# A change to a kernel

A Trainium2 kernel in Tile. Each change is traced through the code before it is run; then its result is given, and at the end why.

## The inputs

From the reference program:

~~~python
D_MODEL = 1024
BATCH = 1
SEQ = 2048
DEPTH = 1
DEC_BATCH = 1
DEC_SEQ = 64
PAST_LEN = 1024
CHUNK = 64
HEAD_DIM = 64
SB_WIDTH = D_MODEL // 2
SB_HEADS = SB_WIDTH // HEAD_DIM
POOL_WIDTH = D_MODEL // 4
POOL_WINDOWS = (2, 4, 8, 16)
POOL_GROUPS = len(POOL_WINDOWS)
POOL_GROUP_DIM = POOL_WIDTH // POOL_GROUPS
POOL_STATE = max(POOL_WINDOWS) - 1
XA_WIDTH = D_MODEL // 4
XA_HEADS = 4
XA_HEAD_DIM = XA_WIDTH // XA_HEADS
N_MEM = 256
MIX_WIDTH = SB_WIDTH + POOL_WIDTH + XA_WIDTH
IN_SIZES = (SB_WIDTH, SB_WIDTH, SB_WIDTH, SB_WIDTH, POOL_WIDTH, POOL_WIDTH, XA_WIDTH, XA_WIDTH)
IN_WIDTH = sum(IN_SIZES)
IN_SPLITS = tuple(int(i) for i in np.cumsum(IN_SIZES)[:-1])
Q_BLOCK = 128
EPS = 1e-6
kernel_name = "stick_breaking_pool_memory_hybrid_step"
_drawn_inputs = setup_inputs
def setup_inputs(seed: int = 0) -> dict:
    key = jax.random.key(seed)
    ks = jax.random.split(key, 17)
    def nrm(k, shape, s=1.0):
        return s * jax.random.normal(k, shape, jnp.float32)
    return {
        "x_prompt": nrm(ks[0], (BATCH, SEQ, D_MODEL)),
        "x_sample": nrm(ks[1], (DEC_BATCH, DEC_SEQ, D_MODEL)),
        "cache_sb_k": nrm(ks[2], (DEPTH, DEC_BATCH, PAST_LEN, SB_HEADS, HEAD_DIM)),
        "cache_sb_v": nrm(ks[3], (DEPTH, DEC_BATCH, PAST_LEN, SB_HEADS, HEAD_DIM)),
        "state_pool": nrm(ks[4], (DEPTH, DEC_BATCH, POOL_STATE, POOL_WIDTH)),
        "cache_mem_k": nrm(ks[5], (DEPTH, DEC_BATCH, N_MEM, XA_HEADS, XA_HEAD_DIM)),
        "cache_mem_v": nrm(ks[6], (DEPTH, DEC_BATCH, N_MEM, XA_HEADS, XA_HEAD_DIM)),
        "mem_prompt": nrm(ks[7], (BATCH, N_MEM, D_MODEL)),
        "g_norm": 1.0 + nrm(ks[8], (DEPTH, D_MODEL), 0.01),
        "w_in": nrm(ks[9], (DEPTH, D_MODEL, IN_WIDTH), D_MODEL ** -0.5),
        "pool_w": nrm(ks[10], (DEPTH, POOL_GROUPS, POOL_GROUP_DIM, POOL_GROUP_DIM), POOL_GROUP_DIM ** -0.5),
        "pool_scale": 1.0 + nrm(ks[11], (DEPTH, POOL_WIDTH), 0.1),
        "g_mem": 1.0 + nrm(ks[12], (DEPTH, D_MODEL), 0.01),
        "w_mem_kv": nrm(ks[13], (DEPTH, D_MODEL, 2 * XA_WIDTH), D_MODEL ** -0.5),
        "w_out": nrm(ks[14], (DEPTH, MIX_WIDTH, D_MODEL), MIX_WIDTH ** -0.5),
        "g_final": 1.0 + nrm(ks[15], (D_MODEL,), 0.01),
    }
def setup_inputs(seed=0):
    import zlib
    import numpy as np
    out = dict(_drawn_inputs(seed))
    spreads = {}
    factors = {'cache_sb_k': 5.24, 'state_pool': 3.14, 'g_norm': 5.838, 'g_mem': 5.747, 'g_final': 5.696}
    for name, (base, spread) in spreads.items():
        noise = np.random.default_rng([zlib.crc32(name.encode()), seed]).standard_normal(out[name].shape)
        drawn = base * np.exp(spread * noise) if base else spread * noise
        out[name] = __import__('jax').numpy.asarray(drawn.astype(out[name].dtype))
    for name, factor in factors.items():
        out[name] = (out[name] * factor).astype(out[name].dtype)
    return out
~~~

## The kernel

This version passes the check below.

~~~python
from contextlib import ExitStack
import concourse.bass as bass
import concourse.tile as tile
from concourse import mybir
from concourse.masks import make_identity
from concourse._compat import with_exitstack
F32 = mybir.dt.float32
F32R = mybir.dt.float32r
BF16 = mybir.dt.bfloat16
I32 = mybir.dt.int32
AF = mybir.ActivationFunctionType
ALU = mybir.AluOpType
AX = mybir.AxisListType
PSUM = bass.MemoryType.PSUM
DRAM = bass.MemoryType.DRAM
P = 128
D = 1024
T = 2048
TS = 64
PAST = 1024
NMEM = 256
KT = D // P
HIST = 15
WINDOWS = (2, 4, 8, 16)
EPS = 1e-6
NB = T // 512
UNIT = 256
NK = PAST + TS
NKB = PAST // P
Q0, K0, V0, G0, U0, GP0, QX0, GX0 = 0, 4, 8, 12, 16, 18, 20, 22
LO, HI = slice(0, 64), slice(64, P)
def f(ap):
    return ap.bitcast(F32)
@with_exitstack
def tile_hybrid_step(
    ctx: ExitStack,
    tc: tile.TileContext,
    x_prompt: bass.AP,
    x_sample: bass.AP,
    cache_sb_k: bass.AP,
    cache_sb_v: bass.AP,
    state_pool: bass.AP,
    cache_mem_k: bass.AP,
    cache_mem_v: bass.AP,
    mem_prompt: bass.AP,
    g_norm: bass.AP,
    w_in: bass.AP,
    pool_w: bass.AP,
    pool_scale: bass.AP,
    g_mem: bass.AP,
    w_mem_kv: bass.AP,
    w_out: bass.AP,
    g_final: bass.AP,
    y_prompt: bass.AP,
    y_sample: bass.AP,
    sb_k_prompt: bass.AP,
    sb_v_prompt: bass.AP,
    pool_prompt: bass.AP,
    mem_k_prompt: bass.AP,
    mem_v_prompt: bass.AP,
    sb_k_sample: bass.AP,
    sb_v_sample: bass.AP,
    pool_sample: bass.AP,
):
    nc = tc.nc
    V, A, G, PE = nc.vector, nc.scalar, nc.gpsimd, nc.tensor
    dma, store = nc.sync.dma_start, nc.gpsimd.dma_start
    x_rows = x_prompt[0]
    xs_rows = x_sample[0]
    win = w_in[0]
    wout = w_out[0]
    wmem = w_mem_kv[0]
    k_new = sb_k_prompt[0, 0].rearrange("t h d -> t (h d)")
    v_new = sb_v_prompt[0, 0].rearrange("t h d -> t (h d)")
    ks_new = sb_k_sample[0, 0].rearrange("t h d -> t (h d)")
    vs_new = sb_v_sample[0, 0].rearrange("t h d -> t (h d)")
    mk_new = mem_k_prompt[0, 0].rearrange("t h d -> t (h d)")
    mv_new = mem_v_prompt[0, 0].rearrange("t h d -> t (h d)")
    const = ctx.enter_context(tc.tile_pool(name="const", bufs=1))
    dram = ctx.enter_context(tc.tile_pool(name="dram", bufs=1, space=DRAM))
    stat = ctx.enter_context(tc.tile_pool(name="stat", bufs=4))
    edge = const.tile([P, 512], F32, name="edge")
    ident = edge[:, 384:]
    make_identity(nc, ident)
    G.memset(edge[:, :384], 0.0)
    k_d = [dram.tile([P, NB, 2, 512], F32, name=f"k_d{p}") for p in range(4)]
    q_d = [dram.tile([P, NB, 2, 512], F32, name=f"q_d{p}") for p in range(4)]
    qx_d = [dram.tile([P, 2, T], F32, name=f"qx_d{p}") for p in range(2)]
    dv_d = [dram.tile([P, NB, 4, P], F32, name=f"dv_d{p}") for p in range(4)]
    vt_d = [dram.tile([P, T], F32, name=f"vt_d{p}") for p in range(4)]
    sg_d = [dram.tile([P, T], F32, name=f"sg_d{p}") for p in range(6)]
    wo_d = [dram.tile([P, 2, D], F32, name=f"wo_d{c}") for c in range(8)]
    mix_d = [dram.tile([P, 8, 512], F32, name=f"mix_d{n}") for n in range(NB)]
    mix_s = const.tile([P, 8, TS], F32, name="mix_s")
    zs = const.tile([P, 24, TS], F32, name="zs")
    eps = const.tile([P, 1], F32, name="eps")
    V.memset(eps, EPS)
    def inverse_rms(total, n):
        v = stat.tile([P, n], F32, name="nr_v")
        V.tensor_scalar(v, total, 1.0 / D, EPS, ALU.mult, ALU.add)
        half = stat.tile([P, n], I32, name="nr_half")
        V.tensor_single_scalar(half, v.bitcast(I32), 1, op=ALU.logical_shift_right)
        y = stat.tile([P, n], F32, name="nr_y")
        V.tensor_scalar(y.bitcast(I32), half, -1.0, float(0x5F3759DF), ALU.mult, ALU.add)
        t = stat.tile([P, n], F32, name="nr_t")
        for _ in range(3):
            V.scalar_tensor_tensor(t, y, -0.5, v, ALU.mult, ALU.mult)
            V.tensor_tensor(t, t, y, ALU.mult)
            V.scalar_tensor_tensor(y, t, 1.5, y, ALU.add, ALU.mult)
        return y
    def root_of(total, n):
        root = stat.tile([P, n], F32, name="nr_root")
        A.activation(root, total, AF.Sqrt, bias=eps, scale=1.0 / D)
        v = stat.tile([P, n], F32, name="nr_v")
        V.tensor_scalar(v, total, 1.0 / D, EPS, ALU.mult, ALU.add)
        y = stat.tile([P, n], F32, name="nr_y")
        V.reciprocal(y, root)
        t = stat.tile([P, n], F32, name="nr_t")
        V.scalar_tensor_tensor(t, y, -0.5, v, ALU.mult, ALU.mult)
        V.tensor_tensor(t, t, y, ALU.mult)
        V.scalar_tensor_tensor(y, t, 1.5, y, ALU.add, ALU.mult)
        return y
    def softmax(s, rows, out):
        n = s.shape[1]
        m = stat.tile([P, 2], F32, name="sm_m")
        V.tensor_reduce(m[:rows, :n], s, AX.X, ALU.max)
        V.tensor_scalar(m[:rows, :n], m[:rows, :n], -1.0, None, ALU.mult)
        z = stat.tile([P, 2], F32, name="sm_z")
        for j in range(n):
            A.activation(
                out[:, j], s[:, j], AF.Exp, bias=m[:rows, j : j + 1], accum_out=z[:rows, j : j + 1]
            )
        zi = stat.tile([P, 2], F32, name="sm_zi")
        V.reciprocal(zi[:rows, :n], z[:rows, :n])
        for j in range(n):
            V.tensor_scalar(out[:, j], out[:, j], zi[:rows, j : j + 1], None, ALU.mult)
    def join(av, out, odd):
        own, other = (HI, LO) if odd else (LO, HI)
        A.copy(out[own], av[other])
        V.tensor_tensor(out[own], av[own], out[own], ALU.add)
    TURN = 3
    class Block:
        def __init__(self, a, j):
            self.a, self.j = a, j
            p, room = a["p"], a["room"]
            self.K = room("K").rearrange("p (a t) -> p a t", a=2)
            dma(f(self.K), k_d[p][:, j])
            self.V = f(room("V")).rearrange("p (b d) -> p b d", b=4)
            dma(self.V, dv_d[p][:, j])
            self.diag = j == a["s"]
            self.later, a["c"] = a["c"], [None] * 4
        def weigh(self, i):
            a, K, room = self.a, self.K, self.a["room"]
            n = P * (i + 1) if self.diag else 512
            w = max(n, 256)
            at = slice(P * i, P * i + P)
            z = room("z")
            for part, keys in ((0, 0), (0, 1), (1, 0)):
                for h, rows in enumerate((LO, HI)):
                    PE.matmul(
                        z[:, h, :w], a["q"][rows, part, at], K[rows, keys, :w],
                        start=(part == keys == 0), stop=(part == 1),
                    )
            c = room("c").rearrange("p (h t) -> p h t", h=2)
            A.activation(c[:, :, :n], z[:, :, :n], AF.Sigmoid, scale=-1.0)
            for h in range(2):
                cc = c[:, h, :n][:, ::-1]
                if self.diag:
                    V.tensor_tensor_scan(cc, cc, edge[:, 512 - n :][:, ::-1], 0.0, ALU.mult, ALU.max)
                else:
                    V.tensor_tensor_scan(cc, cc, cc, self.later[i][:, h, 0:1], ALU.mult, ALU.bypass)
            a["c"][i] = c
        def turn(self, kb, between):
            room = self.a["room"]
            i0 = kb if self.diag else 0
            turned = []
            for h in range(2):
                pt = room("pt").rearrange("p (i q) -> p i q", i=4)
                for i in range(i0, 4):
                    PE.transpose(pt[:, i], self.cs[i][:, h, kb * P : kb * P + P], ident)
                w = room("w").rearrange("p (i q) -> p i q", i=4)
                A.copy(w[:, i0:], pt[:, i0:])
                turned.append(w)
            between()
            return kb, i0, turned
        def gather(self, kb, i0, turned):
            a, j = self.a, self.j
            room, p, s = a["room"], a["p"], a["s"]
            if self.diag and kb == 0:
                a["av"] = room("av")
            for h, rows in enumerate((LO, HI)):
                PE.matmul(
                    a["av"][rows, i0 * P :], self.V[:, kb, rows], turned[h][:, i0:],
                    start=(self.diag and kb == 0), stop=(j == 0 and kb == 3),
                )
            if j == 0 and kb == 0:
                cols = slice(512 * s, 512 * s + 512)
                a["vt"], a["sg"] = room("vt"), room("sg")
                dma(a["vt"], vt_d[p][:, cols])
                dma(a["sg"], sg_d[p][:, cols])
            if j == 0 and kb == 3:
                o = room("o")
                V.tensor_tensor(o, a["av"], a["vt"], ALU.add)
                G.tensor_tensor(o, o, a["sg"], ALU.mult)
                store(mix_d[s][:, p], o)
    class Stream:
        def __init__(self, more):
            self.halves, self.pieces, self.credit = [], [], 0.0
            self.rate, self.more = 0.0, more
        def step(self, block, g):
            t = len(self.halves)
            self.halves.append((block, g))
            self.credit += self.rate
            self.run(self.credit - 2.0)
            turned = []
            b, old = self.halves[t - TURN] if t >= TURN else (None, 0)
            if b is not None:
                turned = [b.turn(2 * old + k, lambda: self.run(1.0)) for k in range(2)]
            if block is not None:
                for i in (2 * g, 2 * g + 1):
                    block.weigh(i)
                if g == 1:
                    block.cs = block.a["c"]
            for what in turned:
                b.gather(*what)
            self.credit = min(self.credit, 6.0)
        def run(self, n):
            n = min(n, self.credit)
            while n >= 1.0 and self.piece():
                n -= 1.0
                self.credit -= 1.0
        def piece(self):
            if not self.pieces:
                self.pieces += self.more()
            if self.pieces:
                thunk = self.pieces.pop(0)
                if thunk is not None:
                    thunk()
                    return True
            return False
        def finish(self):
            for _ in range(TURN):
                self.step(None, 0)
        def attention(self, s, room, before):
            t = 0
            for p in range(4):
                q = room("q").rearrange("p (a t) -> p a t", a=2)
                dma(f(q), q_d[p][:, s])
                a = dict(s=s, p=p, q=q, c=None, room=room)
                for j in range(s, -1, -1):
                    block = Block(a, j)
                    for g in range(2):
                        before(t)
                        self.step(block, g)
                        t += 1
    class Slots:
        def __init__(self):
            self.now, self.work = 0, []
        def after(self, delay, thunk):
            self.work.append((self.now + delay, thunk))
        def tick(self):
            self.now += 1
            for entry in [w for w in self.work if w[0] <= self.now]:
                self.work.remove(entry)
                entry[1]()
        def finish(self):
            while self.work:
                self.tick()
    rings = {}
    slots, ROWS, XSLOTS = Slots(), 2, (1, 7, 13, 16, 17, 20)
    hpool = ctx.enter_context(tc.tile_pool(name="hpool", bufs=1))
    wpool = ctx.enter_context(tc.tile_pool(name="wpool", bufs=2))
    ps_acc = ctx.enter_context(tc.tile_pool(name="ps_acc", bufs=2, space=PSUM))
    ps_t = ctx.enter_context(tc.tile_pool(name="ps_t", bufs=2, space=PSUM))
    last_scope = ctx.enter_context(ExitStack())
    ps_x = last_scope.enter_context(tc.tile_pool(name="ps_x", bufs=1, space=PSUM))
    ps_last = last_scope.enter_context(tc.tile_pool(name="ps_last", bufs=1, space=PSUM))
    sizes = [512, 512, 512, 512 + TS]
    hh = [hpool.tile([P, KT, sizes[n]], F32R, tag=f"hh{n}", name=f"hh{n}") for n in range(NB)]
    hl = [hpool.tile([P, KT, sizes[n]], F32R, tag=f"hl{n}", name=f"hl{n}") for n in range(NB - 1)]
    mscope = ctx.enter_context(ExitStack())
    mpool = mscope.enter_context(tc.tile_pool(name="mpool", bufs=1))
    mks = [mpool.tile([P, NMEM], F32R, name=f"mks{h}") for h in range(4)]
    mvs = [mpool.tile([P, 2, 4, 64], F32R, name=f"mvs{p}") for p in range(2)]
    scope = mscope.enter_context(ExitStack())
    norm = scope.enter_context(tc.tile_pool(name="norm", bufs=2))
    st = st0 = scope.enter_context(tc.tile_pool(name="st0", bufs=2))
    def normed(rows, n, gains, name, then=None):
        xts = [norm.tile([P, D], F32, tag="xt", name=f"xt_{name}{i}", bufs=4) for i in range(len(rows))]
        total = stat.tile([P, 2], F32, name="total")
        if n < P:
            V.memset(total, 1.0)
        for i, (xt, src) in enumerate(zip(xts, rows)):
            dma(xt[:n], src)
            if then:
                then()
            sq = ps_last.tile([P, D], F32, tag="acc3", name=f"sq_{name}")
            A.activation(sq[:n], xt[:n], AF.Square, accum_out=total[:n, i : i + 1])
        m = len(rows)
        r = root_of(total[:, :m], m)
        for i, xt in enumerate(xts):
            V.scalar_tensor_tensor(xt[:n], xt[:n], r[:n, i : i + 1], gains[:n], ALU.mult, ALU.mult)
        return xts
    def to_columns(xt, n, hi, lo, at, half):
        pt = ps_t.tile([P, 4, P], F32, tag="pt", name="pt_x")
        for j in range(4):
            k = 4 * half + j
            PE.transpose(pt[:, j, :n], xt[:n, k * P : (k + 1) * P], ident[:n, :n])
        h, l = (t[:, 4 * half : 4 * half + 4, at : at + n] for t in (hi, lo))
        A.copy(h, pt[:, :, :n])
        V.tensor_tensor(l, pt[:, :, :n], f(h), ALU.subtract)
    order = [QX0, QX0 + 1, GX0, GX0 + 1, U0, GP0, U0 + 1, GP0 + 1]
    order += [c0 + p for c0 in (K0, V0, Q0) for p in range(4)] + [G0, G0 + 1]
    loaded = {}
    def load_ahead():
        if order:
            c = order.pop(0)
            loaded[c] = split_weights(win[:, c * P : (c + 1) * P].rearrange("(k p) m -> p k m", p=P), wpool)
    def chunk_of(c):
        while c not in loaded:
            load_ahead()
        return loaded.pop(c)
    def split_weights(src, pool):
        wr = wpool.tile([P, KT, P], F32, tag="wr", name="wr", bufs=1)
        dma(wr, src)
        return split(wr, pool)
    def split(wr, pool):
        wh = pool.tile([P, KT, P], F32R, tag="wh", name="wh")
        wl = pool.tile([P, KT, P], F32R, tag="wl", name="wl")
        V.tensor_copy(wh, wr)
        for ks, e in ((slice(0, 4), V), (slice(4, 8), G if st is st0 else V)):
            e.tensor_tensor(wl[:, ks], wr[:, ks], f(wh[:, ks]), ALU.subtract)
        return wh, wl
    def multiply(out, w, hi, lo, k):
        wh, wl = w
        PE.matmul(out, wh[:, k], hi, start=(k == 0), stop=False)
        PE.matmul(out, wh[:, k], lo, start=False, stop=False)
        PE.matmul(out, wl[:, k], hi, start=False, stop=(k == KT - 1))
    def projection(w, n, chunk):
        if n < NB - 1:
            acc = rings["acc"][0].rearrange("p (a b) -> p a b", a=2) if rings else ps_acc.tile([P, 2, 256], F32, tag="acc", name="acc")
            parts = [(acc.rearrange("p a b -> p (a b)"), slice(0, 512))]
        else:
            acc = ps_last.tile([P, 2, 512], F32, tag="acc3", name="acc3")
            parts = [(acc[:, 0, :256], slice(0, 256)), (acc[:, 1, : 256 + TS], slice(256, 512 + TS))]
        def piece(k):
            for out, cols in parts:
                multiply(out, w, hh[n][:, k, cols], hl[n][:, k, cols], k)
            if k == KT - 1 and n == NB - 1:
                A.copy(zs[:, chunk], acc[:, 1, 256 : 256 + TS])
            return acc[:, :, :256]
        return [lambda k=k: piece(k) for k in range(KT)]
    def project(w, n, chunk):
        for piece in projection(w, n, chunk):
            acc = piece()
            slots.tick()
        return acc
    def halves(t):
        return t.rearrange("p (a b) -> p a b", a=2)
    def rows_of(src, out, n_tiles):
        pt = ps_t.tile([P, 4, P], F32, tag="pt", name="pt_r")
        for j in range(n_tiles):
            PE.transpose(pt[:, j], src[:, j * P : (j + 1) * P], ident)
        rt = st.tile([P, n_tiles, P], F32, tag="rt", name="rt", bufs=1)
        A.copy(rt[:, :n_tiles], pt[:, :n_tiles])
        store(out.rearrange("(j p) c -> p j c", p=P), rt[:, :n_tiles])
        return rt
    def split_values(rt, vv, n):
        r4 = rt[:, :n].rearrange("p n (h d) -> p n h d", h=2)
        V.tensor_copy(vv[:, :n, 0::3], r4)
        G.tensor_tensor(vv[:, :n, 1:3], r4, f(vv[:, :n, 0::3]), ALU.subtract)
    scratch = hpool.tile([P, KT, sizes[3]], F32, tag="hl3", name="scratch").rearrange("p k m -> p (k m)")
    mh, ml = hh[3][:, :, :NMEM], hh[3][:, :, NMEM : 2 * NMEM]
    gm = scratch[:, 3 * D : 4 * D]
    gn = norm.tile([P, D], F32, name="gn", bufs=1)
    root_of(eps, 1)
    def mem_chunk(c):
        src = wmem[:, c * P : (c + 1) * P].rearrange("(k p) m -> p k m", p=P)
        raw = scratch[:, (c % 3) * D : (c % 3 + 1) * D].rearrange("p (k m) -> p k m", k=KT)
        dma(raw, src)
        w = split(raw, wpool)
        acc = ps_acc.tile([P, 512], F32, tag="acc", name="acc_m")
        for k in range(KT):
            multiply(acc[:, :NMEM], w, mh[:, k], ml[:, k], k)
        zf = st.tile([P, NMEM], F32, tag="zf", name="zf")
        A.copy(zf, acc[:, :NMEM])
        p = c % 2
        if c < 2:
            even, odd = mks[2 * p], mks[2 * p + 1]
            A.copy(even[LO], acc[LO, :NMEM])
            A.copy(odd[HI], acc[HI, :NMEM])
            V.tensor_tensor(even[HI], acc[LO, :NMEM], f(even[LO]), ALU.subtract)
            V.tensor_tensor(odd[LO], acc[HI, :NMEM], f(odd[HI]), ALU.subtract)
            return lambda: rows_of(zf, mk_new[:, p * P : (p + 1) * P], 2)
        return lambda: split_values(rows_of(zf, mv_new[:, p * P : (p + 1) * P], 2), mvs[p], 2)
    def norm_group(n):
        pieces = []
        for t in range(4 * n, 4 * n + 4, 2):
            xts = []
            def piece(i, half, t=t, xts=xts):
                if not xts:
                    xts += normed([x_rows[u * P : (u + 1) * P, :] for u in (t, t + 1)], P, gn, f"x{t}_")
                to_columns(xts[i], P, hh[n], hl[n], ((t + i) % 4) * P, half)
            pieces += [lambda i=i, half=half, piece=piece: piece(i, half) for i in range(2) for half in range(2)]
        return pieces
    def norm_sample():
        (xt,) = normed([xs_rows], TS, gn, "s")
        for half in range(2):
            to_columns(xt, TS, hh[3], hl[3], 512, half)
    def tokens(n):
        return slice(512 * n, 512 * n + 512)
    def gate(acc, out):
        A.activation(out, acc, AF.Sigmoid)
        V.tensor_tensor(out, acc, out, ALU.mult)
    def queries(acc, n, c):
        q = st.tile([P, 2, 512], F32R, tag="s", name="q")
        hi, lo = halves(q[:, 0]), halves(q[:, 1])
        A.activation(hi, acc, AF.Copy, scale=0.125)
        V.scalar_tensor_tensor(lo, acc, 0.125, f(hi), ALU.mult, ALU.subtract)
        store(q_d[c][:, n] if c < 4 else qx_d[c - 4][:, :, tokens(n)], f(q))
    def gates(acc, n, c):
        sg = st.tile([P, 512], F32, tag="zf", name="sg")
        gate(acc, halves(sg))
        store(sg_d[c][:, tokens(n)], sg)
    def keys(acc, n, p):
        zf = st.tile([P, 512], F32, tag="zf", name="zf")
        V.tensor_copy(halves(zf), acc)
        k = st.tile([P, 2, 512], F32R, tag="s", name="k")
        A.copy(halves(k[:, 0]), acc)
        G.tensor_tensor(k[:, 1], zf, f(k[:, 0]), ALU.subtract)
        store(k_d[p][:, n], f(k))
        slots.after(ROWS, lambda: rows_of(zf, k_new[tokens(n), p * P : (p + 1) * P], 4))
    def values(acc, n, p):
        zv = st.tile([P, 1 + 512], F32, tag="zf", name="zv")
        if n:
            V.tensor_copy(zv[:, 0:1], last_values[0][:, 512:])
        else:
            V.memset(zv[:, 0:1], 0.0)
        last_values[:] = [zv]
        A.copy(halves(zv[:, 1:]), acc)
        store(vt_d[p][:, tokens(n)], zv[:, 1:])
        two = st.tile([P, 2, 512], F32, tag="s", name="dv")
        dz, dr = two[:, 0], two[:, 1].rearrange("p (j c) -> p j c", j=4)
        G.tensor_tensor(dz, zv[:, :512], zv[:, 1:], ALU.subtract)
        def rows():
            rows_of(zv[:, 1:], v_new[tokens(n), p * P : (p + 1) * P], 4)
            pt = ps_t.tile([P, 4, P], F32, tag="pt", name="pt_d")
            for j in range(4):
                PE.transpose(pt[:, j], dz[:, j * P : (j + 1) * P], ident)
            A.copy(dr, pt)
            store(dv_d[p][:, n], dr)
        slots.after(ROWS, rows)
    last_values = []
    mxs = normed([mem_prompt[0, :P, :]], P, gm, "m0", lambda: dma(gm, g_mem[0:1, :].broadcast_to([P, D])))
    mxs += normed([mem_prompt[0, P:, :]], P, gm, "m1")
    for t in range(2):
        for half in range(2):
            to_columns(mxs[t], P, mh, ml, t * P, half)
    dma(gn, g_norm[0:1, :].broadcast_to([P, D]))
    turns = norm_group(0)
    rest = None
    for c in range(4):
        later = mem_chunk(c)
        for _ in range(2):
            turns.pop(0)()
        if rest:
            rest()
        rest = later
    w2 = [chunk_of(QX0), chunk_of(QX0 + 1)]
    rest()
    hl.append(hpool.tile([P, KT, sizes[3]], F32R, tag="hl3", name="hl3"))
    for n in range(NB):
        turns = norm_group(n + 1) if n + 1 < NB else []
        for p in range(2):
            pieces = projection(w2[p], n, QX0 + p)
            for k, piece in enumerate(pieces):
                acc = piece()
                if k % 2 and turns:
                    turns.pop(0)()
            queries(acc, n, 4 + p)
            if n == NB - 1 and p == 0:
                load_ahead()
        if n == 2:
            norm_sample()
    scope.close()
    st = scope.enter_context(tc.tile_pool(name="st1", bufs=2))
    wsplit = scope.enter_context(tc.tile_pool(name="wsplit", bufs=1))
    def split_out(c):
        src = wout[c * P : (c + 1) * P, :].rearrange("p (k m) -> p k m", k=KT)
        for i, part in enumerate(split_weights(src, wsplit)):
            store(wo_d[c][:, i], f(part.rearrange("p k m -> p (k m)")))
    for p in range(2):
        w = chunk_of(GX0 + p)
        for n in range(NB):
            gates(project(w, n, GX0 + p), n, 4 + p)
            if n == 0:
                load_ahead()
            if n == 2:
                split_out(p)
    counts = st.tile([P, 2, 16], F32, name="counts", bufs=1)
    pw = st.tile([P, 2, P], F32, name="pw", bufs=1)
    V.memset(pw, 0.0)
    psc = st.tile([P, 2], F32, name="psc", bufs=1)
    for c in range(2):
        for j in range(2):
            w, rows = WINDOWS[2 * c + j], slice(64 * j, 64 * j + 64)
            for i in range(16):
                V.memset(counts[rows, c, i : i + 1], 1.0 / min(i + 1, w))
            dma(pw[rows, c, 64 * j : 64 * j + 64], pool_w[0, 2 * c + j])
        dma(psc[:, c : c + 1], pool_scale[0, c * P : (c + 1) * P].rearrange("(p o) -> p o", o=1))
    def pooled(u, c, n, first):
        out = st.tile([P, 512], F32, tag="pl", name="pooled", bufs=4)
        s = u
        width = 1
        for j in range(2):
            rows = slice(64 * j, 64 * j + 64)
            w = WINDOWS[2 * c + j]
            while width < w:
                nxt = st.tile([P, HIST + 512], F32, tag=f"ps{width.bit_length() % 2}", name="psum_w", bufs=1)
                a = 2 * width - 1
                act = slice(0, P) if j == 0 else rows
                G.tensor_tensor(
                    nxt[act, a : HIST + n], s[act, a : HIST + n],
                    s[act, a - width : HIST + n - width], ALU.add,
                )
                s, width = nxt, 2 * width
            V.scalar_tensor_tensor(
                out[rows, :n], s[rows, HIST : HIST + n], 1.0 / w, u[rows, HIST : HIST + n],
                ALU.mult, ALU.subtract,
            )
            if first:
                t = stat.tile([P, 16], F32, name="pfirst")
                V.tensor_tensor(t[rows], s[rows, HIST : HIST + 16], counts[rows, c], ALU.mult)
                V.tensor_tensor(out[rows, :16], t[rows], u[rows, HIST : HIST + 16], ALU.subtract)
        return out
    def pool_mix(pl, c, n, gates, out):
        po = ps_t.tile([P, 512], F32, tag="pt", name="po")
        PE.matmul(po[:, :n], pw[:, c], pl[:, :n], start=True, stop=True)
        V.scalar_tensor_tensor(out, po[:, :n], psc[:, c : c + 1], gates, ALU.mult, ALU.mult)
    def sample_pool(c, last):
        cols = slice(c * P, (c + 1) * P)
        hist = st.tile([P, P], F32, tag="ht", name="hist")
        dma(hist[:HIST], state_pool[0, 0, :, cols])
        u = st.tile([P, HIST + 512], F32, tag="u", name="u_s")
        def last_rows(src, out):
            pt = ps_t.tile([P, 512], F32, tag="pt", name="pt_h")
            PE.transpose(pt[:HIST, :P], src, ident)
            ht = st.tile([P, P], F32, tag="ht", name="ht")
            A.copy(ht[:HIST], pt[:HIST, :P])
            store(out[0, 0, :, cols], ht[:HIST])
        def inputs():
            pt = ps_t.tile([P, 512], F32, tag="pt", name="pt_hs")
            PE.transpose(pt[:, :HIST], hist[:HIST], ident[:HIST, :HIST])
            A.copy(u[:, :HIST], pt[:, :HIST])
            V.tensor_copy(u[:, HIST : HIST + TS], zs[:, U0 + c])
            pl = pooled(u, c, TS, False)
            sg = st.tile([P, 512], F32, tag="zf", name="sg_ps")
            gate(zs[:, GP0 + c], sg[:, :TS])
            slots.after(7, lambda: pool_mix(pl, c, TS, sg[:, :TS], mix_s[:, 4 + c]))
            slots.after(2, lambda: last_rows(u[:, TS : TS + HIST], pool_sample))
        slots.after(1, lambda: last_rows(last[:, 512:], pool_prompt))
        slots.after(5, inputs)
    for c in range(2):
        w = chunk_of(U0 + c)
        last, pls = None, []
        for n in range(NB):
            acc = project(w, n, U0 + c)
            u = st.tile([P, HIST + 512], F32, tag="u", name="u")
            if last is None:
                V.memset(u[:, :HIST], 0.0)
            else:
                V.tensor_copy(u[:, :HIST], last[:, 512:])
            A.copy(halves(u[:, HIST:]), acc)
            last = u
            if n == 0:
                load_ahead()
            if n == 2:
                split_out(2 + 3 * c)
            pls.append(pooled(u, c, 512, n == 0))
        w = chunk_of(GP0 + c)
        for n in (3, 0, 1, 2):
            acc = project(w, n, GP0 + c)
            sg = st.tile([P, 512], F32, tag="zf", name="sg_p")
            gate(acc, halves(sg))
            mx = st.tile([P, 512], F32, tag="mx", name="mx_p")
            pool_mix(pls[n], c, 512, sg, mx)
            if n == 3:
                load_ahead()
            if n % 2:
                split_out(3 + 3 * c + n // 2)
            store(mix_d[n][:, 4 + c], mx)
            if n == 0:
                sample_pool(c, last)
    slots.finish()
    scope.close()
    st = scope.enter_context(tc.tile_pool(name="st2", bufs=2))
    xa = mscope.enter_context(tc.tile_pool(name="xa", bufs=1))
    def cross_loads(p, u):
        cols = slice(UNIT * u, UNIT * u + UNIT)
        qx = []
        for j in range(2):
            q = xa.tile([P, 2, UNIT], F32R, tag=f"q{j}", name="qx", bufs=2)
            src = qx_d[p][HI if j else LO, :, cols]
            dma(f(q), src.unsqueeze(0).broadcast_to([2] + list(src.shape)))
            qx.append(q)
        sg = xa.tile([P, UNIT], F32, tag="sg", name="sg_x", bufs=2)
        dma(sg, sg_d[4 + p][:, cols])
        return qx, sg
    def cross(p, u, loads):
        qx, sg = loads
        pr, turned = [None] * 2, [None] * 2
        o = xa.tile([P, UNIT], F32, tag="ox", name="ox")
        def scores(i):
            q = slice(P * i, P * i + P)
            s = ps_x.tile([P, 2, NMEM], F32, tag="x", name="sx")
            for j in range(2):
                PE.matmul(s[:, j], qx[j][:, 0, q], mks[2 * p + j], start=True, stop=False)
                PE.matmul(s[:, j], qx[j][:, 1, q], mks[2 * p + j], start=False, stop=True)
            pr[i] = xa.tile([P, 2, NMEM], F32, tag=f"pr{i}", name="pr")
            softmax(s, P, pr[i])
        def turn(j):
            pt = ps_t.tile([P, 2, 2, P], F32, tag="pt", name="pt_p")
            for b in range(2):
                for i in range(2):
                    PE.transpose(pt[:, b, i], pr[i][:, j, b * P : (b + 1) * P], ident)
            ph = xa.tile([P, 2, UNIT], F32R, tag="ph", name="ph")
            pl = xa.tile([P, 2, UNIT], F32R, tag="plo", name="plo")
            ptf = pt.rearrange("p b i q -> p b (i q)")
            A.copy(ph, ptf)
            V.tensor_tensor(pl, ptf, f(ph), ALU.subtract)
            turned[j] = ph, pl
        def gather(j):
            av = ps_x.tile([P, 512], F32, tag="y", name="avx")
            ph, pl = turned[j]
            for b in range(2):
                mv = mvs[p][:, b, 2 * j : 2 * j + 2].rearrange("p a d -> p (a d)")
                PE.matmul(av[:, :UNIT], mv, ph[:, b], start=(b == 0), stop=False)
                PE.matmul(av[:, :UNIT], mv, pl[:, b], start=False, stop=(b == 1))
            join(av[:, :UNIT], o, j)
            if j:
                G.tensor_tensor(o, o, sg, ALU.mult)
                store(mix_d[u // 2][:, 6 + p, UNIT * (u % 2) : UNIT * (u % 2) + UNIT], o)
        for delay, stage, i in zip(XSLOTS, (scores, scores, turn, gather, turn, gather), (0, 1, 0, 0, 1, 1)):
            slots.after(delay, lambda stage=stage, i=i: stage(i))
    crosses = [(p, u) for p in range(2) for u in range(T // UNIT)]
    loads = cross_loads(*crosses[0])
    def next_cross():
        def ahead():
            nonlocal loads
            if crosses:
                loads = cross_loads(*crosses[0])
        cross(*crosses.pop(0), loads)
        slots.after(12, ahead)
    for make, c0 in ((keys, K0), (values, V0)):
        for p in range(4):
            w = chunk_of(c0 + p)
            for n in range(NB):
                if n % 2 == 0:
                    next_cross()
                make(project(w, n, c0 + p), n, p)
                if n == 0:
                    load_ahead()
    slots.finish()
    mscope.close()
    scope = ctx.enter_context(ExitStack())
    st = scope.enter_context(tc.tile_pool(name="st3", bufs=2))
    sp = scope.enter_context(tc.tile_pool(name="sp", bufs=1))
    def sample_rows(c, name):
        rows = sp.tile([P, P], F32, tag=name, name=name)
        pt = ps_t.tile([P, 4, P], F32, tag="pt", name="pt_z")
        PE.transpose(pt[:TS, 0], zs[:, c], ident)
        A.copy(rows[:TS], pt[:TS, 0])
        return rows
    def diagonal_queries(c):
        qb = sp.tile([P, P], F32, tag="qb", name="qb")
        G.memset(qb, 0.0)
        V.tensor_scalar(qb[LO, LO], zs[LO, c], 0.125, None, ALU.mult)
        V.tensor_scalar(qb[HI, HI], zs[HI, c], 0.125, None, ALU.mult)
        return qb
    def weights_out(w, n, vals, out, delay):
        acc, turned = [], {}
        def turn(g):
            pt = ps_t.tile([P, 4, P], F32, tag="pt", name="pt_w")
            rows, m = vals(g).shape[0], min(4, n - g)
            for i in range(m):
                at = (g + i) * P
                PE.transpose(pt[:rows, i], w[:, at : at + rows], ident)
            turned[g] = sp.tile([P, 4, P], F32, tag="wt", name="wt_s", bufs=2)
            V.tensor_copy(turned[g][:rows, :m], pt[:rows, :m])
        def gather(g):
            if not g:
                acc.append(ps_x.tile([P, 512], F32, tag="y", name="o_s"))
            o = acc[0]
            for i in range(min(4, n - g)):
                v = vals(g + i)
                PE.matmul(o[:, :P], v, turned[g][: v.shape[0], i], start=(g + i == 0), stop=(g + i == n - 1))
            if g + 4 >= n:
                for rows in (LO, HI):
                    V.tensor_copy(out[rows], o[rows, rows])
        for i, g in enumerate(range(0, n, 4)):
            slots.after(delay + 2 * i, lambda g=g: turn(g))
            slots.after(delay + 2 * i + 2, lambda g=g: gather(g))
    def sample_pair(p):
        cols = slice(P * p, P * p + P)
        krow = sample_rows(K0 + p, "krow")
        vrow = sample_rows(V0 + p, "vrow")
        store(ks_new[:, cols], krow[:TS])
        store(vs_new[:, cols], vrow[:TS])
        ck = sp.tile([P, NKB, P], F32, tag="ck", name="ck")
        cv = sp.tile([P, NKB, P], F32, tag="cv", name="cv")
        for dst, src in ((ck, cache_sb_k), (cv, cache_sb_v)):
            dma(dst, src[0, 0].rearrange("(b p) h d -> p b (h d)", p=P)[:, :, cols])
        kt = sp.tile([P, NK], F32, tag="kt", name="kt")
        r = sp.tile([P, NK + 1], F32, tag="r", name="r_s")
        b = sp.tile([P, NK], F32, tag="b", name="b_s")
        def keys_turned(g):
            pt = ps_t.tile([P, 4, P], F32, tag="pt", name="pt_ck")
            for j in range(4):
                PE.transpose(pt[:, j], ck[:, 4 * g + j], ident)
            A.copy(kt[:, 512 * g : 512 * g + 512].rearrange("p (j q) -> p j q", j=4), pt)
        V.tensor_copy(kt[:, PAST:], zs[:, K0 + p])
        qb = []
        def scores(a):
            w = min(512, NK - a)
            z = ps_x.tile([P, 512], F32, tag="x", name="z_s")
            PE.matmul(z[:, :w], qb[0], kt[:, a : a + w], start=True, stop=True)
            A.activation(r[:, a : a + w], z[:, :w], AF.Sigmoid, scale=-1.0)
            A.activation(b[:, a : a + w], z[:, :w], AF.Sigmoid)
        def weights():
            V.memset(r[:, NK:], 1.0)
            for rows in (LO, HI):
                for t, fill in ((r, 1.0), (b, 0.0)):
                    G.affine_select(t[rows, PAST:NK], t[rows, PAST:NK], [[-1, TS]], ALU.is_gt, fill, base=0, channel_multiplier=1)
            rr = r[:, :NK][:, ::-1]
            V.tensor_tensor_scan(rr, rr, b, 1.0, ALU.mult, ALU.bypass)
            G.tensor_tensor(b, b, r[:, 1:], ALU.mult)
        slots.after(4, lambda: qb.append(diagonal_queries(Q0 + p)))
        slots.after(4, lambda: keys_turned(0))
        slots.after(5, lambda: keys_turned(1))
        for i in range(3):
            slots.after(7 + 2 * i, lambda i=i: scores(512 * i))
        slots.after(11, weights)
        weights_out(b, NKB + 1, lambda kb: cv[:, kb] if kb < NKB else vrow[:TS], mix_s[:, p], 20)
    def sample_cross(p):
        cols = slice(P * p, P * p + P)
        ck = sp.tile([P, 2, P], F32, tag="ck", name="cmk")
        cv = sp.tile([P, 2, P], F32, tag="cv", name="cmv")
        for dst, src in ((ck, cache_mem_k), (cv, cache_mem_v)):
            dma(dst, src[0, 0].rearrange("(b p) h d -> p b (h d)", p=P)[:, :, cols])
        kt = sp.tile([P, NMEM], F32, tag="kt", name="ktm")
        qb = diagonal_queries(QX0 + p)
        pr = sp.tile([P, 1, NMEM], F32, tag="b", name="pr_s")
        def keys_turned():
            pt = ps_t.tile([P, 4, P], F32, tag="pt", name="pt_cm")
            for j in range(2):
                PE.transpose(pt[:, j], ck[:, j], ident)
            A.copy(kt.rearrange("p (j q) -> p j q", j=2), pt[:, :2])
        def scores():
            s = ps_x.tile([P, 512], F32, tag="x", name="s_s")
            PE.matmul(s[:, :NMEM], qb, kt, start=True, stop=True)
            softmax(s[:, :NMEM].rearrange("p (o n) -> p o n", o=1), P, pr)
        slots.after(8, keys_turned)
        slots.after(10, scores)
        weights_out(pr[:, 0], 2, lambda kb: cv[:, kb], mix_s[:, 6 + p], 14)
    for p in range(2):
        slots.after((2, 15)[p], lambda p=p: sample_cross(p))
    for p in range(4):
        slots.after((30, 54, 78, 102)[p], lambda p=p: sample_pair(p))
    for p in range(4):
        w = chunk_of(Q0 + p)
        for n in (3, 0, 1, 2):
            queries(project(w, n, Q0 + p), n, p)
            if n == 3:
                load_ahead()
    slots.finish()
    ws = [chunk_of(G0), chunk_of(G0 + 1)]
    scope.close()
    st = ctx.enter_context(tc.tile_pool(name="st4", bufs=2))
    wg = ctx.enter_context(tc.tile_pool(name="wg", bufs=2))
    for c in (G0 + 2, G0 + 3):
        ws.append(split_weights(win[:, c * P : (c + 1) * P].rearrange("(k p) m -> p k m", p=P), wg))
    for n in (3, 0):
        for p in range(4):
            gates(project(ws[p], n, G0 + p), n, p)
    for c0, m0, m in ((G0, 0, 4), (GX0, 6, 2)):
        sg = st.tile([P, 4, TS], F32, tag="sgs", name="sg_s", bufs=1)
        gate(zs[:, c0 : c0 + m], sg[:, :m])
        V.tensor_tensor(mix_s[:, m0 : m0 + m], mix_s[:, m0 : m0 + m], sg[:, :m], ALU.mult)
    ring = ctx.enter_context(tc.tile_pool(name="ring", bufs=1))
    def place(name, dtype):
        n = int(name[-1])
        return hpool.tile([P, KT, sizes[n]], dtype, tag=name, name=f"at_{name}").rearrange("p k m -> p (k m)")
    def cut(t, at, *sizes):
        out = []
        for n in sizes:
            out.append(t[:, at : at + n])
            at += n
        return out
    h3, l3 = place("hh3", F32R), place("hl3", F32)
    h0, l0 = place("hh0", F32R), place("hl0", F32)
    last_scope.close()
    ps_z = ctx.enter_context(tc.tile_pool(name="ps_z", bufs=1, space=PSUM))
    more_c = [ring.tile([P, 1024], F32, name=f"more_c{i}") for i in range(1)]
    more_w = ring.tile([P, 3 * 512], F32, name="more_w")
    ends = ring.tile([P, 6 * 512], F32, name="ends")
    rings.update({
        "K": cut(h3, 0, 1024, 1024, 1024) + cut(h0, 0, 1024),
        "q": cut(h3, 3072, 1024) + cut(h0, 1024, 1024),
        "V": cut(h3, 4096, 512) + cut(h0, 2048, 512, 512, 512, 512),
        "c": cut(l3, 0, 1024, 1024, 1024, 1024) + cut(l0, 0, 1024, 1024, 1024, 1024) + more_c,
        "w": cut(l3, 4096, 512) + cut(more_w, 0, 512, 512, 512),
        "o": cut(ends, 0, 512, 512),
        "vt": cut(ends, 1024, 512, 512),
        "sg": cut(ends, 2048, 512, 512),
        "z": [ps_z.tile([P, 2, 512], F32, name=f"z{i}") for i in range(2)],
        "av": [ps_acc.tile([P, 512], F32, tag="acc", name="av")],
        "acc": [ps_acc.tile([P, 512], F32, tag="acc", name="acc2")],
    })
    def room(name):
        if name == "pt":
            return ps_t.tile([P, 512], F32, tag="pt", name="pt")
        rings[name].append(rings[name].pop(0))
        return rings[name][-1]
    wo = {}
    def wo_part(c, part):
        return wo[(c // 4, part)][:, D * (c % 4) : D * (c % 4) + D]
    loads = []
    def weights_out_at(half):
        for i, part in enumerate("hl"):
            wo[half, part] = place(f"h{part}{half + 1}", F32R)
            for c in range(4 * half, 4 * half + 4):
                loads.append(lambda c=c, i=i, part=part: dma(f(wo_part(c, part)), wo_d[c][:, i]))
    def tokens_done():
        weights_out_at(1)
        wo["gf"], wo["sq"] = (wg.tile([P, D], F32, tag="wh", name=n) for n in ("gf", "sq"))
        loads.append(lambda: dma(wo["gf"], g_final.rearrange("(o d) -> o d", o=1).broadcast_to([P, D])))
    class Rows:
        def __init__(self, t):
            self.n = n = TS if t is None else P
            if t is None:
                self.m, x_src, self.y_dst = mix_s, xs_rows, y_sample[0]
            else:
                rows = slice(t * P, (t + 1) * P)
                x_src, self.y_dst = x_rows[rows, :], y_prompt[0, rows, :]
                self.m = wpool.tile([P, KT, P], F32, tag="wr", name="m", bufs=1)
                dma(self.m, mix_d[t // 4][:, :, (t % 4) * P : (t % 4) * P + P])
            self.xt = wg.tile([P, D], F32, tag="wl", name="xo")
            dma(self.xt[:n], x_src)
            self.mh = wpool.tile([P, KT, P], F32R, tag="wh", name="mh")
            self.ml = self.mh[:, :, TS:] if t is None else wpool.tile([P, KT, P], F32R, tag="wl", name="ml")
            self.total = stat.tile([P, 2], F32, name="total_o")
            if n < P:
                V.memset(self.total, 1.0)
            self.parts = 4
        def split(self):
            if self.parts:
                self.parts -= 1
                k = KT // 4
                c = slice(k * self.parts, k * self.parts + k)
                m, mh, ml = (t[:, c, : self.n] for t in (self.m, self.mh, self.ml))
                A.copy(mh, m)
                G.tensor_tensor(ml, m, f(mh), ALU.subtract)
        def piece(self, half, c):
            n, xt = self.n, self.xt
            cols = slice(512 * half, 512 * half + 512)
            if c == 0:
                self.acc = room("z")[:, half] if done else room("acc")
            k = KT - 1 - c
            out, mh, ml = self.acc, self.mh[:, k], self.ml[:, k]
            wh, wl = wo_part(k, "h")[:, cols], wo_part(k, "l")[:, cols]
            passes = [(out, mh, wh), (out, ml, wh)][: 2 if n == P else 1] + [(out[:n], mh[:, :n], wl)]
            if c == 7:
                passes.reverse()
            for i, (o, m, w) in enumerate(passes):
                PE.matmul(o, m, w, start=(c == i == 0), stop=(c == 7 and i == len(passes) - 1))
            if c == 7:
                for i in range(0, P, n):
                    V.tensor_tensor(xt[:n, cols], out[i : i + n], xt[:n, cols], ALU.add)
                A.activation(wo["sq"][:n, cols], xt[:n, cols], AF.Square, accum_out=self.total[:n, half : half + 1])
        def finish(self):
            n, xt = self.n, self.xt
            total = stat.tile([P, 1], F32, name="total_s")
            V.tensor_tensor(total, self.total[:, 0:1], self.total[:, 1:2], ALU.add)
            r = (root_of if done else inverse_rms)(total, 1)
            for half in range(2):
                cols = slice(512 * half, 512 * half + 512)
                V.scalar_tensor_tensor(xt[:n, cols], xt[:n, cols], r[:n], wo["gf"][:n, cols], ALU.mult, ALU.mult)
                if done:
                    store(self.y_dst[:, cols], xt[:n, cols])
            if not done:
                store(self.y_dst, xt[:n])
    following, settled, SETTLED = [], [], 3
    def follow():
        if ready and not following:
            following.append(Rows(ready.pop(0)))
    def output_rows():
        if len(settled) >= SETTLED:
            follow()
        if not following:
            return []
        rows = following.pop()
        while rows.parts:
            rows.split()
        pieces = []
        for half in range(2):
            for c in range(KT):
                def piece(half=half, c=c):
                    rows.piece(half, c)
                    i = KT * half + c
                    if i == 1:
                        follow()
                    elif i > 3 and (i - 1) % 3 == 0 and following:
                        following[0].split()
                    if i == 15:
                        rows.finish()
                pieces.append(piece)
                if c == KT - 1 and not done:
                    pieces.append(None)
        return pieces
    ready, done = [], False
    left = [(n, p) for n in (1, 2) for p in range(4)]
    def more():
        if not left:
            return output_rows()
        n, p = left.pop(0)
        pieces = projection(ws[p], n, G0 + p)
        last = pieces.pop()
        def end():
            gates(last(), n, p)
            if p == 3:
                (None, lambda: weights_out_at(0), tokens_done)[n]()
        return pieces + [end, None]
    stream = Stream(more)
    for s in range(NB):
        stream.rate = ((8 * KT + 16) / 8, (4 * 2 * KT + 8) / 14, (5 * 2 * KT) / 22, (4 * 2 * KT) / 30)[s]
        def before(t):
            for load in loads[:2]:
                load()
            if "gf" in wo and not loads:
                settled.append(t)
                if len(settled) == SETTLED:
                    ready.append(None)
            del loads[:2]
            if s and t == TURN + 2:
                ready.extend(range(4 * (s - 1), 4 * s))
        stream.attention(s, room, before)
    stream.finish()
    done = True
    ready.extend(range(T // P - 4, T // P))
    while stream.piece():
        pass
_INS = [
    "x_prompt", "x_sample", "cache_sb_k", "cache_sb_v", "state_pool", "cache_mem_k", "cache_mem_v",
    "mem_prompt", "g_norm", "w_in", "pool_w", "pool_scale", "g_mem", "w_mem_kv", "w_out", "g_final",
]
_OUTS = [
    (1, T, D), (1, TS, D), (1, 1, T, 8, 64), (1, 1, T, 8, 64), (1, 1, HIST, 256),
    (1, 1, NMEM, 4, 64), (1, 1, NMEM, 4, 64), (1, 1, TS, 8, 64), (1, 1, TS, 8, 64), (1, 1, HIST, 256),
]
def kernel(**inputs):
    import numpy as np
    import concourse.bacc as bacc
    from concourse.bass_utils import run_bass_kernel_spmd
    nc = bacc.Bacc("TRN2", target_bir_lowering=False, num_devices=1)
    arrays, args = {}, []
    for name in _INS:
        a = np.ascontiguousarray(inputs[name])
        arrays[f"in_{name}_dram"] = a
        args.append(
            nc.dram_tensor(f"in_{name}_dram", a.shape, mybir.dt.from_np(a.dtype), kind="ExternalInput").ap()
        )
    for i, shape in enumerate(_OUTS):
        args.append(nc.dram_tensor(f"out_{i}_dram", shape, F32, kind="ExternalOutput").ap())
    with tile.TileContext(nc) as tc:
        tile_hybrid_step(tc, *args)
    r = run_bass_kernel_spmd(nc, [arrays], core_ids=[0])
    return tuple(r.results[0][f"out_{i}_dram"] for i in range(len(_OUTS)))
~~~

## The check

Each version is built for the chip and then run in the instruction-level simulator with its race detector on. The run must end, and the outputs must be finite and agree with the reference within bounds. A version can fail by a data race, a semaphore race, a deadlock, NaN or inf, wrong values, a read of memory that it has not written, or a refusal by the build. The simulator fills memory that was never written with NaN and refuses most reads of bytes that still belong to an earlier tile. Tile gives a tile its slot at its first write; tiles of one tag take their slots in the order in which the code first writes them, while other ready work may be reordered; a deadlock over slots is found when the kernel is built.

## Change 1, to the kernel above

~~~diff
--- before.py
+++ after.py
@@ -170,18 +170,19 @@
                 else:
                     V.tensor_tensor_scan(cc, cc, cc, self.later[i][:, h, 0:1], ALU.mult, ALU.bypass)
             a["c"][i] = c
-        def turn(self, kb, between):
+        def turn(self, kb):
             room = self.a["room"]
             i0 = kb if self.diag else 0
-            turned = []
+            pts = [room("pt").rearrange("p (h i q) -> p h i q", h=2, i=4) for _ in range(2)]
             for h in range(2):
-                pt = room("pt").rearrange("p (i q) -> p i q", i=4)
                 for i in range(i0, 4):
-                    PE.transpose(pt[:, i], self.cs[i][:, h, kb * P : kb * P + P], ident)
-                w = room("w").rearrange("p (i q) -> p i q", i=4)
-                A.copy(w[:, i0:], pt[:, i0:])
-                turned.append(w)
-            between()
+                    for rows, pt in zip((LO, HI), pts):
+                        c = self.cs[i][rows, h, kb * P : kb * P + P]
+                        PE.transpose(pt[:, h, i], c, ident[rows, rows])
+            w = room("w").rearrange("p (h i q) -> p h i q", h=2, i=4)
+            for rows, pt in zip((LO, HI), pts):
+                A.copy(w[:, :, i0:, rows], pt[:, :, i0:])
+            turned = w.rearrange("p h i q -> p h (i q)")
             return kb, i0, turned
         def gather(self, kb, i0, turned):
             a, j = self.a, self.j
@@ -190,7 +191,7 @@
                 a["av"] = room("av")
             for h, rows in enumerate((LO, HI)):
                 PE.matmul(
-                    a["av"][rows, i0 * P :], self.V[:, kb, rows], turned[h][:, i0:],
+                    a["av"][rows, i0 * P :], self.V[:, kb, rows], turned[:, h, i0 * P :],
                     start=(self.diag and kb == 0), stop=(j == 0 and kb == 3),
                 )
             if j == 0 and kb == 0:
@@ -211,16 +212,16 @@
             t = len(self.halves)
             self.halves.append((block, g))
             self.credit += self.rate
-            self.run(self.credit - 2.0)
             turned = []
             b, old = self.halves[t - TURN] if t >= TURN else (None, 0)
-            if b is not None:
-                turned = [b.turn(2 * old + k, lambda: self.run(1.0)) for k in range(2)]
-            if block is not None:
-                for i in (2 * g, 2 * g + 1):
-                    block.weigh(i)
-                if g == 1:
-                    block.cs = block.a["c"]
+            for k in range(2):
+                if b is not None:
+                    turned.append(b.turn(2 * old + k))
+                if block is not None:
+                    block.weigh(2 * g + k)
+            if block is not None and g == 1:
+                block.cs = block.a["c"]
+            self.run(self.credit)
             for what in turned:
                 b.gather(*what)
             self.credit = min(self.credit, 6.0)
@@ -801,17 +802,17 @@
     last_scope.close()
     ps_z = ctx.enter_context(tc.tile_pool(name="ps_z", bufs=1, space=PSUM))
     more_c = [ring.tile([P, 1024], F32, name=f"more_c{i}") for i in range(1)]
-    more_w = ring.tile([P, 3 * 512], F32, name="more_w")
-    ends = ring.tile([P, 6 * 512], F32, name="ends")
+    more_w = ring.tile([P, 2 * 1024], F32, name="more_w")
+    ends = ring.tile([P, 5 * 512], F32, name="ends")
     rings.update({
         "K": cut(h3, 0, 1024, 1024, 1024) + cut(h0, 0, 1024),
         "q": cut(h3, 3072, 1024) + cut(h0, 1024, 1024),
         "V": cut(h3, 4096, 512) + cut(h0, 2048, 512, 512, 512, 512),
         "c": cut(l3, 0, 1024, 1024, 1024, 1024) + cut(l0, 0, 1024, 1024, 1024, 1024) + more_c,
-        "w": cut(l3, 4096, 512) + cut(more_w, 0, 512, 512, 512),
-        "o": cut(ends, 0, 512, 512),
-        "vt": cut(ends, 1024, 512, 512),
-        "sg": cut(ends, 2048, 512, 512),
+        "w": cut(more_w, 0, 1024, 1024),
+        "o": cut(l3, 4096, 512) + cut(ends, 0, 512),
+        "vt": cut(ends, 512, 512, 512),
+        "sg": cut(ends, 1536, 512, 512),
         "z": [ps_z.tile([P, 2, 512], F32, name=f"z{i}") for i in range(2)],
         "av": [ps_acc.tile([P, 512], F32, tag="acc", name="av")],
         "acc": [ps_acc.tile([P, 512], F32, tag="acc", name="acc2")],
~~~

### Trace

1. The diff, hunk by hunk.
- `turn`: drops `between`; takes two `pt` tiles (PSUM, tag "pt", [128, 512] fp32, one bank each) viewed as (h=2, i=4, q=64); transposes 64-row halves of `cs[i]` with `ident[rows, rows]`; takes one `w` room of 1024 columns viewed as (2, 4, 128); two ScalarE copies.
- `gather`: the moving operand becomes `turned[:, h, i0 * P :]`.
- `step`: turn and weigh interleave per k; all background pieces run after them and before the gathers.
- Rings: `more_w` 1536 to 2048 columns, `ends` 3072 to 2560; "w" is two rooms of 1024; `l3[4096:4608]` moves from "w" to "o"; "vt" and "sg" shift.

2. Shapes in the transposes. The input `cs[i][rows, h, kb*P : kb*P+P]` is [64, 128], so its transpose is [128, 64]. `pt[:, h, i]` is [128, 64], since 512 / (2·4) = 64. `ident[HI, HI]` is the 64×64 identity on partitions 64–127, the same start partition as `c[HI]`. The Trainium skill, "TensorE: Matmul & The Clock Gate", states that the row position comes from where both operands start in SBUF, at 0/32/64/96. Here 0 and 64 are used, and both operands agree.

3. Do two row tiles write one bank? The Trainium skill, "PSUM — Partial Sum Buffer", warns that TensorE writes from different row tiles into one bank collide. `zip((LO, HI), pts)` sends every LO transpose to `pts[0]` and every HI transpose to `pts[1]`. Both tiles are live until their copies, and two live tiles hold different banks. In the next turn the new `pts[0]` may land on a bank that held a HI tile, but its first write waits for the release of that tile, which depends on the ScalarE copy, which waits for the HI transposes. Each transpose clears written-bits only; the columns h·256 + i·64 … +64 are disjoint and nothing accumulates there.

4. Slots of tag "pt", `bufs=2`. Turn k=0 writes both slots, first `pts[0]` then `pts[1]`. The two copies follow and depend only on those transposes and on the `w` room. `weigh(2g)` comes next and uses `z`, not `pt`. Turn k=1 needs both slots, freed by the k=0 copies, which were traced before. Background pieces in this phase (`projection` into `rings["acc"]`, `gates`, `Rows.piece`) never take "pt". No cycle forms.

5. Copies. `w[:, :, i0:, rows]` has shape [128, 2, 4−i0, 64], and so has `pt[:, :, i0:]`: three free dimensions, fp32 PSUM to fp32 SBUF on ScalarE, a legal pairing. `rows` here slices the free query axis: LO transposes hold queries 0–63 of tile i, HI queries 64–127. So `w[key, h, i, q] = c_i[q, h, kb·128 + key]`, the content that `turned[h][key, i, q]` held before. On the diagonal with kb=2, i0=2: transposes write i=2,3 for both h, copies read exactly i=2,3. With kb=3 only i=3. `weigh` wrote n = 128(i+1) columns for tile i, which covers block kb ≤ i. No unwritten PSUM or `c` byte is read.

6. `gather`. `turned[:, h, i0*P:]` is [128, 512 − 128·i0], matching `av[rows, i0*P:]`. It reads the columns that the two copies together wrote. Flags and outputs are untouched; operand types stay fp32.

7. The "w" ring has two rooms. In a step, k=0 takes room A, k=1 room B, and both gathers are traced at the end of the same step. The next step rewrites A after those reads in program order, and Tile orders the write behind them. Background pieces never call `room("w")`. Two rooms suffice.

8. The "c" ring, the real risk: nine rooms (4 + 4 + 1). Does a weigh overwrite a `c` that a later turn or scan still reads? Number the allocations: block B (steps 2B, 2B+1) takes 4B … 4B+3, in room number mod 9. With `TURN = 3`, half (B, 0) turns at step 2B+3 (kb 0, 1) and (B, 1) at step 2B+4 (kb 2, 3).
- Step 2B+3: weighs allocate 4B+6 and 4B+7, overwriting 4B−3 and 4B−2, of block B−1, whose last turn was at step 2B+2 and whose `later` use for those tiles (i=1, 2 by block B) ended at step 2B+1.
- Step 2B+4: order is turn(B, kb=2), weigh allocating 4B+8, turn(B, kb=3), weigh allocating 4B+9. 4B+8 overwrites 4B−1, tile 3 of block B−1, last turned at step 2B+2 and last read as `later[3]` at step 2B+1. 4B+9 overwrites 4B, tile 0 of block B, after turn kb=3 has been traced; its `later[0]` read by block B+1 was at step 2B+2.
With numbers, B=0: step 4 turns kb=2, allocates number 8 (room 8, fresh), turns kb=3 reading rooms 0–3 (only room 3, as block 0 is diagonal), then number 9 takes room 0. For a full block, B=5: allocations 20–23 in rooms 2–5; step 14 allocates 28 (room 1) between the turns and 29 (room 2) after both. The ninth room gives exactly the margin needed. In `finish`, `block` is None and no weigh runs.

9. `block.cs` is set at step 2B+1 and first used at 2B+3. The list is the one created in this block's `__init__`; the next block replaces `a["c"]` with a new list, leaving it intact.

10. Ring offsets. `ends` has 2560 columns: "o" 0–511, "vt" 512–1535, "sg" 1536–2559, disjoint and in range. `l3` has 8·576 = 4608 columns; "c" uses 0–4095, "o" 4096–4607. `o` is written whole by the VectorE add before GpSimd and the store read it. "vt" and "sg" are loaded whole by DMA. The `ring` pool was 1024 + 1536 + 3072 = 5632 columns and is 1024 + 2048 + 2560 = 5632: no growth. PSUM pools are unchanged.

11. Background pieces now run between weighs and gathers, up to the whole credit. They use "acc" while `done` is false, never "z" or "av". Do `Rows` read `mix_d` too early? Rows of block s−1 become ready at t == 5 of attention s; the last store to `mix_d[s-1]` is traced in the gather three steps after the last step of s−1, at t = 2 of s. The `wo` loads are issued in `before`, two per step, and `settled` grows only once `loads` is empty, which gates `follow`. For s=0, eight steps at rate 10 give 80 credit against 64 projection pieces; a `None` ends a run early and the credit cap of 6 limits carry, which only delays pieces. Leftovers drain in `while stream.piece()`. `follow` at `i == 1` is reached only through rows already gated. `room("z")` in `Rows.piece` is used only after `finish`.

12. Weighing. The layout is equivalent (steps 5, 6), slots do not cycle (4), space is equal (10). The riskiest new accesses are the row-tile transposes, separated by `zip((LO, HI), pts)` into two banks, and the weigh between the two turns, which lands on room (4B+8) mod 9, held by a finished block because `more_c` makes nine rooms. A refusal of the 64-row transpose is the residual risk, and no printed line points to it. The version is expected to pass.

Verdict before the run: it passes the check (chance of passing: 80 in 100).

### Result

The version passed the check. It also gave the right result on a Trainium2 chip.

## Why change 1 passed

A near version failed with a data race:

~~~text
PsumBankConflict: PSUM bank conflict (core 0): PE WRITE(pt_6673) and the earlier PE WRITE(pt_6673) both use PSUM bank 3, partitions 0-31, and nothing orders them: the earlier instruction is PE instruction #3759 and engine PE is only synchronized with PE instructions through #3746. PSUM collision: two Tensor Engine matmuls from different row tiles (stationary operands at SBUF partitions 0 and 64, tiling mode 64x128) write the same PSUM bank quadrant (partitions 0-127 and 0-127) without ordering. The PE array runs different row tiles of one tiling mode concurrently; on trn2 this is NRT error 1004 (PSUM_COLLISION) at 4 or more fp32 columns per matmul and silently wrong sums at 1-2 columns.
[cut]
~~~

From that version to this one (the hunks that bear on the fault; one other is left out):

~~~diff
--- before.py
+++ after.py
@@ -174,15 +174,14 @@
             room = self.a["room"]
             i0 = kb if self.diag else 0
-            pts = [room("pt").rearrange("p (i q) -> p i q", i=4) for _ in range(2)]
-            for i in range(i0, 4):
-                for pair in ((LO, HI), (HI, LO)):
-                    for h, rows in enumerate(pair):
+            pts = [room("pt").rearrange("p (h i q) -> p h i q", h=2, i=4) for _ in range(2)]
+            for h in range(2):
+                for i in range(i0, 4):
+                    for rows, pt in zip((LO, HI), pts):
                         c = self.cs[i][rows, h, kb * P : kb * P + P]
-                        PE.transpose(pts[h][:, i, rows], c, ident[rows, rows])
-            turned = []
-            for pt in pts:
-                w = room("w").rearrange("p (i q) -> p i q", i=4)
-                A.copy(w[:, i0:], pt[:, i0:])
-                turned.append(w)
+                        PE.transpose(pt[:, h, i], c, ident[rows, rows])
+            w = room("w").rearrange("p (h i q) -> p h i q", h=2, i=4)
+            for rows, pt in zip((LO, HI), pts):
+                A.copy(w[:, :, i0:, rows], pt[:, :, i0:])
+            turned = w.rearrange("p h i q -> p h (i q)")
             return kb, i0, turned
         def gather(self, kb, i0, turned):
@@ -193,5 +192,5 @@
             for h, rows in enumerate((LO, HI)):
                 PE.matmul(
-                    a["av"][rows, i0 * P :], self.V[:, kb, rows], turned[h][:, i0:],
+                    a["av"][rows, i0 * P :], self.V[:, kb, rows], turned[:, h, i0 * P :],
                     start=(self.diag and kb == 0), stop=(j == 0 and kb == 3),
                 )
@@ -811,8 +810,8 @@
         "V": cut(h3, 4096, 512) + cut(h0, 2048, 512, 512, 512, 512),
         "c": cut(l3, 0, 1024, 1024, 1024, 1024) + cut(l0, 0, 1024, 1024, 1024, 1024) + more_c,
-        "w": cut(l3, 4096, 512) + cut(more_w, 0, 512, 512, 512),
-        "o": cut(ends, 0, 512, 512),
-        "vt": cut(ends, 1024, 512, 512),
-        "sg": cut(ends, 2048, 512, 512),
+        "w": cut(more_w, 0, 1024, 1024),
+        "o": cut(l3, 4096, 512) + cut(ends, 0, 512),
+        "vt": cut(ends, 512, 512, 512),
+        "sg": cut(ends, 1536, 512, 512),
         "z": [ps_z.tile([P, 2, 512], F32, name=f"z{i}") for i in range(2)],
         "av": [ps_acc.tile([P, 512], F32, tag="acc", name="av")],
~~~

The most fragile place is the pair of 64-row transposes in `turn`. `cs[i][LO, …]` starts at SBUF partition 0 and `cs[i][HI, …]` at 64, so they are different row tiles, and each writes a [128, 64] output on all 128 PSUM partitions. The rule comes from the Trainium skill, "PSUM — Partial Sum Buffer", and the message agrees: TensorE writes from different row tiles of one tiling mode must not use one bank quadrant without ordering.

The near version broke it. `pts[h][:, i, rows]` chose the tile by head, so for each `i` the pairs `(LO, HI)` and `(HI, LO)` put one LO and one HI transpose into each tile, at columns 0–63 and 64–127 of `[:, i]`. Disjoint columns do not help. The message matches: two PE writes to `pt_6673`, bank 3, operands at partitions 0 and 64, tiling mode 64x128. It does not name `h` or `i`. By the message this is error 1004 on trn2; the near version on a chip: not run.

This version chooses the tile by row half: `for rows, pt in zip((LO, HI), pts)` with `pt[:, h, i]`. Each bank gets one row tile. The head moves into the columns, 2·4·64 = 512, and the two copies into `w[:, :, i0:, rows]` restore the query order. That needs rooms of 1024 columns, which `cut(more_w, 0, 1024, 1024)` supplies.

The trace in hindsight. Step 3 decided it: `zip((LO, HI), pts)` gives each row tile its own bank, the line the near version lacked. Steps 8 and 10 recount correctly: allocation 28 lands in room 1, 29 in room 2, and the `ring` pool stays at 5632 columns.

Step 11 has one false statement: "Leftovers drain in `while stream.piece()`". `piece` returns False on a `None`, so a `None` queued while `done` was false and still waiting would end that loop early and leave the last rows unwritten. The outcome is unaffected, because the credit uses up those pieces and their `None` entries before `finish` ends, as the pass shows.

The doubt in step 12, a refusal of the 64-row transpose, is settled by the build and the chip run.

To carry over. When a change splits a transpose or matmul into halves that start at SBUF partitions 0 and 64 and nothing orders them, check that the index choosing the PSUM bank is the row half, since disjoint columns of one bank quadrant still collide.
